# Moving the sums of squares of the three later pre-norms from GpSimd to the Vector engine

A Trainium2 kernel in raw Bass, reviewed for correctness before it was run.

## The reference

~~~python
import jax, jax.numpy as jnp
from jax import lax
import numpy as np
D_MODEL = 2048
BATCH = 1
SEQ = 256
DEPTH = 1
CHUNK = 64
HEAD_DIM = 128
D_MIX = D_MODEL
W_A = 6 * HEAD_DIM
W_B = 6 * HEAD_DIM
N_POOL_GROUPS = 4
POOL_WINDOWS = (2, 4, 8, 16)
G_C = HEAD_DIM
W_C = N_POOL_GROUPS * G_C
D_IN_TOT = 3 * W_A + 2 * W_B + W_C
K_SHORT = 3
K_CONFORMER = 31
K_FFN = 3
D_FF = 5632
RMS_EPS = 1e-6
LN_EPS = 1e-5
def rms_norm(x, g):
    xf = x.astype(jnp.float32)
    y = xf * lax.rsqrt(jnp.mean(xf * xf, axis=-1, keepdims=True) + RMS_EPS)
    return (y * g.astype(jnp.float32)).astype(x.dtype)
def layer_norm(x, g, b):
    xf = x.astype(jnp.float32)
    mu = jnp.mean(xf, axis=-1, keepdims=True)
    var = jnp.mean(jnp.square(xf - mu), axis=-1, keepdims=True)
    y = (xf - mu) * lax.rsqrt(var + LN_EPS)
    return (y * g.astype(jnp.float32) + b.astype(jnp.float32)).astype(x.dtype)
def causal_depthwise_conv(x, w):
    k, c = w.shape
    return lax.conv_general_dilated(
        x, w[:, None, :].astype(x.dtype),
        window_strides=(1,), padding=[(k - 1, 0)],
        dimension_numbers=("NWC", "WIO", "NWC"),
        feature_group_count=c)
def trailing_mean_minus_self(x, window):
    s = x.shape[1]
    xf = x.astype(jnp.float32)
    c = jnp.cumsum(xf, axis=1)
    c_shift = jnp.pad(c, ((0, 0), (window, 0), (0, 0)))[:, :s]
    counts = jnp.minimum(jnp.arange(1, s + 1, dtype=jnp.float32), float(window))[None, :, None]
    return ((c - c_shift) / counts - xf).astype(x.dtype)
def short_gated_conv_mixer(u_a, conv_w):
    b_gate, c_gate, v = jnp.split(u_a, 3, axis=-1)
    return b_gate * causal_depthwise_conv(c_gate * v, conv_w)
def conformer_conv_mixer(u_b, conv_w, conv_b, ln_g, ln_b):
    val, gate = jnp.split(u_b, 2, axis=-1)
    glu = val * jax.nn.sigmoid(gate)
    y = causal_depthwise_conv(glu, conv_w) + conv_b
    y = layer_norm(y, ln_g, ln_b)
    return jax.nn.silu(y)
def multiscale_pool_mixer(u_c, pool_w, pool_scale):
    bsz, s, _ = u_c.shape
    groups = u_c.reshape(bsz, s, N_POOL_GROUPS, G_C)
    pooled = jnp.stack(
        [trailing_mean_minus_self(groups[:, :, gi], w) for gi, w in enumerate(POOL_WINDOWS)],
        axis=2)
    mixed = jnp.einsum("bsgc,gcd->bsgd", pooled, pool_w)
    return mixed.reshape(bsz, s, W_C) * pool_scale
def conv_gated_mlp(h, w_up, conv_w, conv_b, w_down):
    up = h @ w_up
    up = causal_depthwise_conv(up, conv_w) + conv_b
    gate, val = jnp.split(up, 2, axis=-1)
    return (jax.nn.silu(gate) * val) @ w_down
def first_inputs(seed: int = 0) -> dict:
    key = jax.random.key(seed)
    ks = jax.random.split(key, 20)
    f32 = jnp.float32
    nrm = lambda k, shape, scale: jax.random.normal(k, shape, f32) * scale
    gain = lambda k, shape: 1.0 + 0.05 * jax.random.normal(k, shape, f32)
    return {
        "x": jax.random.normal(ks[0], (BATCH, SEQ, D_MODEL), f32),
        "norm_mix_pre": gain(ks[1], (DEPTH, D_MODEL)),
        "norm_mix_post": gain(ks[2], (DEPTH, D_MODEL)),
        "norm_ffn_pre": gain(ks[3], (DEPTH, D_MODEL)),
        "norm_ffn_post": gain(ks[4], (DEPTH, D_MODEL)),
        "w_in": nrm(ks[5], (DEPTH, D_MODEL, D_IN_TOT), D_MODEL ** -0.5),
        "conv_a_w": nrm(ks[6], (DEPTH, K_SHORT, W_A), K_SHORT ** -0.5),
        "conv_b_w": nrm(ks[7], (DEPTH, K_CONFORMER, W_B), K_CONFORMER ** -0.5),
        "conv_b_bias": nrm(ks[8], (DEPTH, W_B), 0.01),
        "ln_b_gain": gain(ks[9], (DEPTH, W_B)),
        "ln_b_bias": nrm(ks[10], (DEPTH, W_B), 0.01),
        "pool_w": nrm(ks[11], (DEPTH, N_POOL_GROUPS, G_C, G_C), G_C ** -0.5),
        "pool_scale": 1.0 + 0.1 * jax.random.normal(ks[12], (DEPTH, W_C), f32),
        "w_out": nrm(ks[13], (DEPTH, D_MIX, D_MODEL), D_MIX ** -0.5),
        "w_up": nrm(ks[14], (DEPTH, D_MODEL, 2 * D_FF), D_MODEL ** -0.5),
        "conv_ffn_w": nrm(ks[15], (DEPTH, K_FFN, 2 * D_FF), K_FFN ** -0.5),
        "conv_ffn_bias": nrm(ks[16], (DEPTH, 2 * D_FF), 0.01),
        "w_down": nrm(ks[17], (DEPTH, D_FF, D_MODEL), D_FF ** -0.5),
    }
def first_block(x, norm_mix_pre, norm_mix_post, norm_ffn_pre, norm_ffn_post,
              w_in, conv_a_w, conv_b_w, conv_b_bias, ln_b_gain, ln_b_bias,
              pool_w, pool_scale, w_out, w_up, conv_ffn_w, conv_ffn_bias, w_down):
    for l in range(DEPTH):
        h = rms_norm(x, norm_mix_pre[l])
        u = h @ w_in[l]
        u_a = u[..., :3 * W_A]
        u_b = u[..., 3 * W_A:3 * W_A + 2 * W_B]
        u_c = u[..., 3 * W_A + 2 * W_B:]
        y_a = short_gated_conv_mixer(u_a, conv_a_w[l])
        y_b = conformer_conv_mixer(u_b, conv_b_w[l], conv_b_bias[l], ln_b_gain[l], ln_b_bias[l])
        y_c = multiscale_pool_mixer(u_c, pool_w[l], pool_scale[l])
        y = jnp.concatenate([y_a, y_b, y_c], axis=-1) @ w_out[l]
        x = x + rms_norm(y, norm_mix_post[l])
        h = rms_norm(x, norm_ffn_pre[l])
        f = conv_gated_mlp(h, w_up[l], conv_ffn_w[l], conv_ffn_bias[l], w_down[l])
        x = x + rms_norm(f, norm_ffn_post[l])
    return x
M_HEADS = 4
M_HEAD_DIM = 256
M_WIDTH = M_HEADS * M_HEAD_DIM
M_CHUNK = 128
CONV_WIDTH = 4
A_HEADS = 8
A_HEAD_DIM = 128
A_WIDTH = A_HEADS * A_HEAD_DIM
MOBA_BLOCK = 256
MOBA_TOPK = 3
Q_BLOCK = 128
ROPE_THETA = 10000.0
D_FF_2 = 4 * D_MODEL
NORM_EPS = 1e-6
SPLITS = (M_WIDTH, M_WIDTH, M_WIDTH, M_WIDTH, M_HEADS, M_HEADS,
          A_WIDTH, A_WIDTH, A_WIDTH, D_MODEL, D_MODEL)
IN_COLS = 4 * M_WIDTH + 2 * M_HEADS + 3 * A_WIDTH + 2 * D_MODEL
def rmsnorm(x, w):
    xf = x.astype(jnp.float32)
    y = xf * lax.rsqrt(jnp.mean(xf * xf, axis=-1, keepdims=True) + NORM_EPS)
    return (y * w.astype(jnp.float32)).astype(x.dtype)
def split_cols(u):
    outs, start = [], 0
    for width in SPLITS:
        outs.append(u[..., start:start + width])
        start += width
    return outs
def to_heads(u, n_heads):
    B, S, C = u.shape
    return u.reshape(B, S, n_heads, C // n_heads).transpose(0, 2, 1, 3)
def causal_depthwise_conv_2(u, w, b):
    S = u.shape[1]
    up = jnp.pad(u, ((0, 0), (CONV_WIDTH - 1, 0), (0, 0)))
    out = b
    for j in range(CONV_WIDTH):
        out = out + w[j] * up[:, j:j + S]
    return out
def apply_rope(x, positions):
    D = x.shape[-1]
    inv_freq = 1.0 / (ROPE_THETA ** (jnp.arange(0, D, 2, dtype=jnp.float32) / D))
    ang = positions.astype(jnp.float32)[..., None] * inv_freq
    ang = jnp.concatenate([ang, ang], axis=-1)[:, None]
    xf = x.astype(jnp.float32)
    x1, x2 = xf[..., :D // 2], xf[..., D // 2:]
    rot = jnp.concatenate([-x2, x1], axis=-1)
    return (xf * jnp.cos(ang) + rot * jnp.sin(ang)).astype(x.dtype)
def mlstm_chunkwise(q, k, v, i_pre, f_pre):
    B, H, S, D = q.shape
    L = M_CHUNK
    NC = S // L
    f32 = jnp.float32
    q = q.astype(f32).reshape(B, H, NC, L, D)
    k = (k.astype(f32) * (D ** -0.5)).reshape(B, H, NC, L, D)
    v = v.astype(f32).reshape(B, H, NC, L, D)
    log_f = jax.nn.log_sigmoid(f_pre.astype(f32)).reshape(B, H, NC, L)
    log_i = i_pre.astype(f32).reshape(B, H, NC, L)
    b = jnp.cumsum(log_f, axis=-1)
    F = b[..., -1]
    w = F[..., None] - b + log_i
    m_loc = jnp.max(w, axis=-1)
    e = jnp.exp(w - m_loc[..., None])
    C_loc = jnp.einsum('bhclv,bhclk->bhcvk', v * e[..., None], k)
    n_loc = jnp.einsum('bhcl,bhclk->bhck', e, k)
    def step(carry, xs):
        C, n, m = carry
        Fc, Cl, nl, ml = xs
        m_new = jnp.maximum(Fc + m, ml)
        a = jnp.exp(Fc + m - m_new)
        g = jnp.exp(ml - m_new)
        C_new = a[..., None, None] * C + g[..., None, None] * Cl
        n_new = a[..., None] * n + g[..., None] * nl
        return (C_new, n_new, m_new), (C, n, m)
    init = (jnp.zeros((B, H, D, D), f32), jnp.zeros((B, H, D), f32), jnp.zeros((B, H), f32))
    xs = (jnp.moveaxis(F, 2, 0), jnp.moveaxis(C_loc, 2, 0),
          jnp.moveaxis(n_loc, 2, 0), jnp.moveaxis(m_loc, 2, 0))
    _, (C_prev, n_prev, m_prev) = lax.scan(step, init, xs)
    C_prev = jnp.moveaxis(C_prev, 0, 2)
    n_prev = jnp.moveaxis(n_prev, 0, 2)
    m_prev = jnp.moveaxis(m_prev, 0, 2)
    a_log = b + m_prev[..., None]
    d_log = b[..., :, None] - b[..., None, :] + log_i[..., None, :]
    causal = jnp.tril(jnp.ones((L, L), dtype=bool))
    d_log = jnp.where(causal, d_log, -jnp.inf)
    m_t = jnp.maximum(a_log, jnp.max(d_log, axis=-1))
    s_ts = jnp.einsum('bhctd,bhcsd->bhcts', q, k) * jnp.exp(d_log - m_t[..., None])
    inter = jnp.exp(a_log - m_t)
    num = (inter[..., None] * jnp.einsum('bhcvk,bhctk->bhctv', C_prev, q)
           + jnp.einsum('bhcts,bhcsv->bhctv', s_ts, v))
    den = inter * jnp.einsum('bhck,bhctk->bhct', n_prev, q) + jnp.sum(s_ts, axis=-1)
    h = num / jnp.maximum(jnp.abs(den), jnp.exp(-m_t))[..., None]
    return h.reshape(B, H, S, D)
def moba_attention(q, k, v):
    B, H, S, D = q.shape
    BS = MOBA_BLOCK
    NB = -(-S // BS)
    K_SEL = min(MOBA_TOPK, NB)
    pad = NB * BS - S
    kp = jnp.pad(k, ((0, 0), (0, 0), (0, pad), (0, 0))).reshape(B, H, NB, BS, D)
    vp = jnp.pad(v, ((0, 0), (0, 0), (0, pad), (0, 0))).reshape(B, H, NB, BS, D)
    k_mean = jnp.mean(kp.astype(jnp.float32), axis=3)
    scale = D ** -0.5
    NQB = S // Q_BLOCK
    blk_ids = jnp.arange(NB)
    b_idx = jnp.arange(B)[:, None, None, None]
    h_idx = jnp.arange(H)[None, :, None, None]
    n_sel = K_SEL * BS
    def one_block(qb):
        start = qb * Q_BLOCK
        qf = lax.dynamic_slice_in_dim(q, start, Q_BLOCK, axis=2).astype(jnp.float32)
        own = start // BS
        gate = jnp.einsum('bhqd,bhnd->bhqn', qf, k_mean)
        gate = jnp.where(blk_ids < own, gate, -jnp.inf)
        _, sel = lax.top_k(gate, K_SEL)
        valid = jnp.arange(K_SEL) < own
        k_sel = kp[b_idx, h_idx, sel].astype(jnp.float32)
        v_sel = vp[b_idx, h_idx, sel].astype(jnp.float32)
        s_sel = jnp.einsum('bhqd,bhqnkd->bhqnk', qf, k_sel) * scale
        s_sel = jnp.where(valid[:, None], s_sel, -jnp.inf).reshape(B, H, Q_BLOCK, n_sel)
        k_own = lax.dynamic_index_in_dim(kp, own, axis=2, keepdims=False).astype(jnp.float32)
        v_own = lax.dynamic_index_in_dim(vp, own, axis=2, keepdims=False).astype(jnp.float32)
        s_own = jnp.einsum('bhqd,bhkd->bhqk', qf, k_own) * scale
        q_pos = start + jnp.arange(Q_BLOCK)
        k_pos = own * BS + jnp.arange(BS)
        s_own = jnp.where(k_pos[None, :] <= q_pos[:, None], s_own, -jnp.inf)
        p = jax.nn.softmax(jnp.concatenate([s_sel, s_own], axis=-1), axis=-1)
        o = (jnp.einsum('bhqm,bhqmd->bhqd', p[..., :n_sel],
                        v_sel.reshape(B, H, Q_BLOCK, n_sel, D))
             + jnp.einsum('bhqk,bhkd->bhqd', p[..., n_sel:], v_own))
        return o.astype(q.dtype)
    out = lax.map(one_block, jnp.arange(NQB))
    return jnp.moveaxis(out, 0, 2).reshape(B, H, S, D)
def second_inputs(seed: int = 0) -> dict:
    key = jax.random.key(seed)
    ks = jax.random.split(key, 16)
    f32 = jnp.float32
    def gain(k, n):
        return 1.0 + 0.05 * jax.random.normal(k, (DEPTH, n), f32)
    def dense(k, fan_in, fan_out):
        return jax.random.normal(k, (DEPTH, fan_in, fan_out), f32) * (fan_in ** -0.5)
    x = jax.random.normal(ks[0], (BATCH, SEQ, D_MODEL), f32)
    positions = jnp.broadcast_to(jnp.arange(SEQ, dtype=jnp.int32), (BATCH, SEQ))
    f_bias = (jnp.linspace(3.0, 6.0, M_HEADS, dtype=f32)[None, :]
              + 0.1 * jax.random.normal(ks[6], (DEPTH, M_HEADS), f32))
    return {
        'x': x,
        'positions': positions,
        'norm_mix_pre': gain(ks[1], D_MODEL),
        'w_in': dense(ks[2], D_MODEL, IN_COLS),
        'conv_w': jax.random.normal(ks[3], (DEPTH, CONV_WIDTH, 2 * M_WIDTH), f32) * (CONV_WIDTH ** -0.5),
        'conv_b': 0.01 * jax.random.normal(ks[4], (DEPTH, 2 * M_WIDTH), f32),
        'i_bias': 0.1 * jax.random.normal(ks[5], (DEPTH, M_HEADS), f32),
        'f_bias': f_bias,
        'mlstm_norm': gain(ks[7], M_WIDTH),
        'w_branch_m': dense(ks[8], M_WIDTH, D_MODEL),
        'w_branch_a': dense(ks[9], A_WIDTH, D_MODEL),
        'w_out': dense(ks[10], D_MODEL, D_MODEL),
        'norm_mix_post': gain(ks[11], D_MODEL),
        'norm_ffn_pre': gain(ks[12], D_MODEL),
        'w_up': dense(ks[13], D_MODEL, D_FF_2),
        'w_down': dense(ks[14], D_FF_2, D_MODEL),
        'norm_ffn_post': gain(ks[15], D_MODEL),
    }
def second_block(x, positions, norm_mix_pre, w_in, conv_w, conv_b, i_bias, f_bias, mlstm_norm,
              w_branch_m, w_branch_a, w_out, norm_mix_post, norm_ffn_pre, w_up, w_down,
              norm_ffn_post):
    dt = x.dtype
    B, S, _ = x.shape
    for l in range(DEPTH):
        xn = rmsnorm(x, norm_mix_pre[l])
        proj = jnp.einsum('bsd,dc->bsc', xn, w_in[l])
        mq, mk, mv, mo, mi, mf, aq, ak, av, g_m, g_a = split_cols(proj)
        qk = jax.nn.silu(causal_depthwise_conv_2(jnp.concatenate([mq, mk], axis=-1),
                                               conv_w[l], conv_b[l]))
        mq_h = to_heads(qk[..., :M_WIDTH], M_HEADS)
        mk_h = to_heads(qk[..., M_WIDTH:], M_HEADS)
        mv_h = to_heads(mv, M_HEADS)
        i_pre = jnp.transpose(mi + i_bias[l], (0, 2, 1))
        f_pre = jnp.transpose(mf + f_bias[l], (0, 2, 1))
        h = mlstm_chunkwise(mq_h, mk_h, mv_h, i_pre, f_pre)
        h = h * lax.rsqrt(jnp.mean(h * h, axis=-1, keepdims=True) + NORM_EPS)
        h = h.transpose(0, 2, 1, 3).reshape(B, S, M_WIDTH) * mlstm_norm[l].astype(jnp.float32)
        h_m = (h * jax.nn.sigmoid(mo.astype(jnp.float32))).astype(dt)
        aq_h = apply_rope(to_heads(aq, A_HEADS), positions)
        ak_h = apply_rope(to_heads(ak, A_HEADS), positions)
        av_h = to_heads(av, A_HEADS)
        o_a = moba_attention(aq_h, ak_h, av_h)
        h_a = o_a.transpose(0, 2, 1, 3).reshape(B, S, A_WIDTH)
        y_m = jnp.einsum('bsc,cd->bsd', h_m, w_branch_m[l])
        y_a = jnp.einsum('bsc,cd->bsd', h_a, w_branch_a[l])
        merged = jax.nn.sigmoid(g_m) * y_m + jax.nn.sigmoid(g_a) * y_a
        mix_out = jnp.einsum('bsd,de->bse', merged, w_out[l])
        x = x + rmsnorm(mix_out, norm_mix_post[l])
        hn = rmsnorm(x, norm_ffn_pre[l])
        u = jnp.square(jax.nn.relu(jnp.einsum('bsd,df->bsf', hn, w_up[l])))
        y = jnp.einsum('bsf,fd->bsd', u, w_down[l])
        x = x + rmsnorm(y, norm_ffn_post[l])
    return x
def setup_inputs(seed=0):
    out = dict(first_inputs(seed))
    for name, value in second_inputs(seed + 1).items():
        if name != "x":
            out[name + "_2"] = value
    return out
def reference(
    x, norm_mix_pre, norm_mix_post, norm_ffn_pre, norm_ffn_post, w_in, conv_a_w, conv_b_w,
    conv_b_bias, ln_b_gain, ln_b_bias, pool_w, pool_scale, w_out, w_up, conv_ffn_w,
    conv_ffn_bias, w_down, positions_2, norm_mix_pre_2, w_in_2, conv_w_2, conv_b_2, i_bias_2,
    f_bias_2, mlstm_norm_2, w_branch_m_2, w_branch_a_2, w_out_2, norm_mix_post_2,
    norm_ffn_pre_2, w_up_2, w_down_2, norm_ffn_post_2,
):
    x = first_block(
        x, norm_mix_pre, norm_mix_post, norm_ffn_pre, norm_ffn_post, w_in, conv_a_w, conv_b_w,
        conv_b_bias, ln_b_gain, ln_b_bias, pool_w, pool_scale, w_out, w_up, conv_ffn_w,
        conv_ffn_bias, w_down,
    )
    return second_block(
        x, positions_2, norm_mix_pre_2, w_in_2, conv_w_2, conv_b_2, i_bias_2, f_bias_2,
        mlstm_norm_2, w_branch_m_2, w_branch_a_2, w_out_2, norm_mix_post_2, norm_ffn_pre_2,
        w_up_2, w_down_2, norm_ffn_post_2,
    )
_drawn_inputs = setup_inputs
def setup_inputs(seed=0):
    import zlib
    import numpy as np
    out = dict(_drawn_inputs(seed))
    spreads = {}
    factors = {'conv_b_bias': 3.851,
     'ln_b_bias': 8.0,
     'conv_ffn_bias': 5.149,
     'conv_b_2': 8.0,
     'i_bias_2': 64.0}
    for name, (base, spread) in spreads.items():
        noise = np.random.default_rng([zlib.crc32(name.encode()), seed]).standard_normal(out[name].shape)
        drawn = base * np.exp(spread * noise) if base else spread * noise
        out[name] = __import__('jax').numpy.asarray(drawn.astype(out[name].dtype))
    for name, factor in factors.items():
        out[name] = (out[name] * factor).astype(out[name].dtype)
    return out
~~~

## The kernel before

This version passed the check below.

Parts that the change does not touch are left out, as marked.

~~~python
def plan(shapes):
    off, at = {}, 0
    for name, n in shapes:
        off[name] = at
        at += n
    return off, at
PARAM_COLUMNS = [
    ("norm_mix_pre", 16), ("norm_mix_post", 16), ("norm_ffn_pre", 16), ("norm_ffn_post", 16),
    ("norm_mix_pre_2", 16), ("norm_mix_post_2", 16), ("norm_ffn_pre_2", 16), ("norm_ffn_post_2", 16),
    ("conv_a_w", 3 * 6), ("conv_b_w", 31 * 6), ("conv_b_bias", 6), ("ln_b_gain", 6), ("ln_b_bias", 6),
    ("pool_scale", 4), ("conv_ffn_w", 3 * 88), ("conv_ffn_bias", 88),
    ("conv_w_2", 4 * 16), ("conv_b_2", 16), ("mlstm_norm_2", 8), ("gate_bias", 2),
    ("pool_w", 4 * 128),
]
CONST_COLUMNS = [
    ("identity", 128), ("ones", 128), ("keep", 128), ("masked", 128), ("select", 4 * 128),
    ("pool_first", 4 * 16), ("inv_freq", 1), ("epsilon", 3), ("half_pi", 1), ("sign", 1),
]
def turn_parts():
    import math
    import numpy as np
    first = 6.28125
# ... lines 23 to 45 left out
def build(nc, xT, params, consts, positions, w_in, w_out, w_up, w_down,
# ... lines 47 to 52 left out
    ALU, ACT, AX = mybir.AluOpType, mybir.ActivationFunctionType, mybir.AxisListType
    T = 256
    D = 2048
    KT = D // 128
    FF1, FF2 = 5632, 8192
    RAW_SLOTS, SPLIT_SLOTS = 4, 4
    PARAM, N_PARAM = plan(PARAM_COLUMNS)
    CONST, N_CONST = plan(CONST_COLUMNS)
    LO_CREDIT = 2 * RAW_SLOTS
    USED_CREDIT = SPLIT_SLOTS
    PAIR_CREDIT = 4
    ctx = ExitStack()
    with ctx:
# ... lines 66 to 86 left out
        ACT_SPLIT = top[0]
# ... lines 88 to 99 left out
        REGION = 32 * 1024 + 64
        C = region(REGION)
# ... lines 102 to 150 left out
        ps = ctx.enter_context(nc.psum_tensor("ps", [128, 8, 512], f32))
# ... lines 152 to 159 left out
        def sem(name):
            return ctx.enter_context(nc.semaphore(name))
# ... lines 162 to 264 left out
        MERGE_FIRST = (0, 4, 8, 12, 16, 18, 20, 22)
        MERGE_LAST = (3, 7, 11, 15, 17, 19, 21, 23)
        (N_PRE1, N_LN, N_POST1, N_PREF1, N_POSTF1, N_PRE2, N_HEAD) = range(7)
        N_POST2, N_PREF2, N_POSTF2 = (N_HEAD + 4 + n for n in range(3))
        SUMMED = {e: n for n, e in enumerate(
            (N_PRE1, N_POST1, N_PREF1, N_POSTF1, N_PRE2, N_POST2, N_PREF2, N_POSTF2))}
        PRE = {e: n for n, e in enumerate((N_PRE1, N_PREF1, N_PRE2, N_PREF2))}
        POST = {e: n for n, e in enumerate((N_POST1, N_POSTF1, N_POST2, N_POSTF2))}
        NORM_BANK = {N_POSTF1: 0, N_POSTF2: 0}
        FIRST_TWO = [(n % 2, n // 2) for n in range(8)]
        SUMMED_BEFORE = {e: max((f + 1 for f in SUMMED if f < e), default=0) for e in SUMMED}
        ADDED_BEFORE = {e: sum(8 if f in PRE else 6 for f in SUMMED if f < e) for e in SUMMED}
        ROOTS = {e: n for n, e in enumerate(
            (N_PRE1, N_LN, N_POST1, N_POSTF1, *(N_HEAD + h for h in range(4)), N_POST2, N_POSTF2))}
        M_PE, M_ACT, M_DVE = (0, 5, 10), (3, 4, 8, 10, 13, 15), (3, 5, 9, 14, 16)
        A_PE = ((2, 6, 9), (4, 9, 12))
        A_ACT, A_DVE = ((5, 6, 9, 12), (7, 8, 12, 15)), ((5, 7, 13), (7, 9, 16))
        GATE_COLUMNS = 14
        BOUNDARY_SPLITS = {3: 4, 4: 5, 5: 6, 6: 7}
        GAINED = 6
        POOL_PAIRS = 3
        MEAN_SUM, CENTER, SQUARE, VAR_SUM, VAR_ROOT, VAR_SCALE, LN_TANH, LN_SILU, LN_HI, LN_LO = (
            55, 58, 59, 61, 64, 65, 66, 67, 68, 69)
        TAP_PIECES = 39
        TAP_PIECES_3 = 21
        ROUND = 1.5 * 2.0 ** 23
        PI_BELOW = 3.1415925
        TURN_PARTS = turn_parts()
# ... lines 293 to 295 left out
        NARROW, WIDE = 4, 8
# ... lines 297 to 310 left out
        END = M2 + 4 * 8 * WIDE
# ... lines 312 to 339 left out
        SHORT = [(0, 0), (0, 1), (0, 2), (0, 3), (1, 0), (1, 1), (1, 2), (1, 3), (0, 4), (0, 5), (1, 4), (1, 5)]
# ... lines 341 to 364 left out
        def _(sp):
            GAINS = PARAM["conv_a_w"]
# ... lines 367 to 450 left out
            for q in (3, 0, 4, 1, 5, 6, 2, 7):
                if q < POOL_PAIRS:
                    sp.wait_ge(pool_x_ready, q + 1)
                else:
                    sp.wait_ge(x_ready, 16 * POST[N_POSTF2] + q - POOL_PAIRS + 1)
                sp.dma_start(outT[:, 2 * q:2 * q + 2, :], x[:, 2 * q:2 * q + 2, :]).then_inc(stored, 16)
            sp.wait_ge(stored, 8 * 16)
        @block.tensor
        def _(pe):
# ... lines 460 to 507 left out
            def sum_norm(norm):
                pe.wait_ge(squares_added, ADDED_BEFORE[norm] + 8)
                sum_channels([square_sum[:, 0, :]], 7, stat_summed)
            def closing_chunk(norm, n, q, bank, rhs, pieces=8):
# ... lines 512 to 514 left out
                total = ps[:, NORM_BANK.get(norm, 7), 0:T]
                pe.wait_ge(squares_added, ADDED_BEFORE[norm] + 6)
                nc.tensor.matmul(total, ones, square_sum[:, 0, :], start=True, stop=False)
                piece_by_bank(n.plus(pieces - 1), pieces - 1, range(bank, bank + 4), rhs, pieces, closing=True)
                for r in range(2):
                    pe.wait_ge(squares_ready, 8 * SUMMED[norm] + 6 + r + 1)
                    for t in range(2):
                        last = nc.tensor.matmul(total, ones, squares[:, r, t, :], start=False, stop=(r + t == 2))
                last.then_inc(stat_summed, 1)
            def chunk_after_sum(norm, n, q, bank, rhs):
                sum_norm(norm)
# ... lines 526 to 720 left out
        def _(act):
# ... lines 722 to 744 left out
            def square(norm, q, ready, value, source):
# ... lines 746 to 750 left out
                else:
                    act.wait_ge(squares_added, ADDED_BEFORE[norm] + max(q - 2, 1))
                nc.scalar.activation(squares[:, s % 2, :, :], source[:, 2 * q:2 * q + 2, :],
                                     ACT.Square).then_inc(squares_ready, 1)
            def take_root(norm, channels, times=1):
                act.wait_ge(stat_summed, norm + 1)
                at_least(act, scale_ready, ROOTS[norm])
                eps = K("epsilon", {1: 0, 2: 2}[times] if norm != N_LN else 1)
# ... lines 759 to 763 left out
            def load_table(norm):
                at_least(act, scale_ready, ROOTS[norm])
                nc.scalar.activation(root[:, 0:1], ones[:, 0:1], ACT.Sqrt).then_inc(table_loaded, 1)
                act.wait_ge(table_loaded, POST[norm] + 1)
            def high_pair(norm, gain, q, ready, value):
                for k in range(2 * q, 2 * q + 2):
# ... lines 770 to 868 left out
            def gain_pair(norm, q, y):
                gain = {N_POST1: "norm_mix_post", N_POSTF1: "norm_ffn_post", N_POST2: "norm_mix_post_2",
                        N_POSTF2: "norm_ffn_post_2"}[norm]
                act.wait_ge(squares_ready, 8 * SUMMED[norm] + q + 1)
                for k in range(2 * q, 2 * q + 2):
                    nc.scalar.activation(y[:, k, :], y[:, k, :], ACT.Copy, scale=P(gain, k)).then_inc(y_gained, 1)
# ... lines 875 to 888 left out
            def last_chunk(n0, q0, pieces, norm, y, next_piece=None, flip=0):
# ... lines 890 to 893 left out
                for r in range(2):
                    wide_end(Step(q0 + 6), 4 * (1 - flip), Step(n0 + 4 * pieces - 1), r,
                             half=None if r else POST[norm] + 1)
                for r in range(2):
                    y_squares(norm, q0, 6 + r, y)
            def post_and_pre(post, pre, gain, next_piece):
                split(Step(next_piece + 3))
                take_root(post, D)
                for q in range(8):
                    if q in BOUNDARY_SPLITS:
                        split(Step(next_piece + BOUNDARY_SPLITS[q]))
                    high_pair(pre, gain, q, x_ready, 16 * POST[post] + 2 * q + 1)
                    square(pre, q, x_ready, 16 * POST[post] + 2 * q + 2, x)
            def first_pools(n):
                first_mixer(n)
# ... lines 909 to 979 left out
            last_chunk(down1[-1], qdown1[-1], 2 * n, N_POSTF1, y, W2)
            post_and_pre(N_POSTF1, N_PRE2, "norm_mix_pre_2", W2)
            def gate_rows(n):
                if n == 11:
# ... lines 984 to 1000 left out
            def chunk_end_2(c, o):
# ... lines 1002 to 1015 left out
                elif o == 7 and kind in ("q", "k"):
                    is_k = int(kind == "k")
                    act.wait_ge(qk_convolved, 2 * h + is_k + 1)
                    nc.scalar.activation(squares[:, is_k, :, :], (q_m, k_m)[is_k][:, :, :], ACT.Tanh, scale=0.5
                                         ).then_inc(qk_tanh, 1)
                elif o == 5 and kind == "o":
# ... lines 1022 to 1079 left out
            for n in range(7, 4 * 28):
                if n > 7:
                    split(Step(piece2(n)))
                else:
                    act.wait_ge(forget_loaded, 16)
                    for p in range(2):
                        split(Step(G2 + p))
                    take_pre_root(N_PRE2)
                second_mixer(n)
            def merge_end(c, turn, o):
# ... lines 1090 to 1092 left out
                elif o == 5 and c < 4:
                    gate = (gate_pair, squares)[c // 2][:, c % 2, :, :]
                    combined(q)
                    nc.scalar.activation(gate, gate, ACT.Tanh, scale=0.5).then_inc(merge_tanh, 1)
# ... lines 1097 to 1122 left out
            for g in range(4):
                for c in range(4):
                    for p in range(8):
                        if g or c or p > 7:
                            split(Step(M2 + 64 * g + 8 * c + p))
                        if (g, c, p) == (0, 1, 2):
# ... lines 1129 to 1136 left out
            gain_pair(N_POSTF2, 6, y)
            take_root(N_POSTF2, D)
            gain_pair(N_POSTF2, 7, y)
        @block.gpsimd
        def _(pool):
            nc.gpsimd.memset(glu[:, :, 0:30], 0.0).then_inc(cleared, 1)
            nc.gpsimd.memset(cv[:, :, 0:2], 0.0).then_inc(cleared, 1)
            nc.gpsimd.memset(pool_in[:, :, 0:16], 0.0).then_inc(cleared, 1)
            def sum_squares(norm):
                at_least(pool, stat_summed, SUMMED_BEFORE[norm])
                for q in range(1, 8 if norm in PRE else 6):
                    pool.wait_ge(squares_ready, 8 * SUMMED[norm] + q + 1)
                    if q > 1:
                        pool.wait_ge(squares_added, ADDED_BEFORE[norm] + q - 1)
                    nc.gpsimd.tensor_tensor(square_sum[:, :, :],
                                            square_sum[:, :, :] if q > 1 else squares[:, 0, :, :],
                                            squares[:, q % 2, :, :], ALU.add).then_inc(squares_added, 1)
                pool.wait_ge(squares_added, ADDED_BEFORE[norm] + (7 if norm in PRE else 5))
                nc.gpsimd.tensor_tensor(square_sum[:, 0, :], square_sum[:, 0, :], square_sum[:, 1, :], ALU.add
                                        ).then_inc(squares_added, 1)
            def fold_six(tiles, fold):
                nc.gpsimd.tensor_tensor(square_sum[:, :, :], tiles[:, 0:2, :], tiles[:, 2:4, :], ALU.add
                                        ).then_inc(pool_step, 1)
                pool.wait_ge(pool_step, 2 * fold + 1)
                nc.gpsimd.tensor_tensor(square_sum[:, :, :], square_sum[:, :, :], tiles[:, 4:6, :], ALU.add
                                        ).then_inc(pool_step, 1)
                pool.wait_ge(pool_step, 2 * fold + 2)
                nc.gpsimd.tensor_tensor(square_sum[:, 0, :], square_sum[:, 0, :], square_sum[:, 1, :], ALU.add
                                        ).then_inc(ln_folded, 1)
            def long_convolution():
                for k in range(1, 31):
                    pool.wait_ge(tap_ready, 2 * k + 2)
                    at_least(pool, taps_added, k - 1)
                    nc.gpsimd.tensor_tensor(conv_b[:, 4:6, :], conv_b[:, 4:6, :], gate_pair[:, k % 2, :, :], ALU.add
                                            ).then_inc(taps_added, 1)
            for norm in SUMMED:
                sum_squares(norm)
                if norm == N_PRE1:
                    long_convolution()
                    pool.wait_ge(stat_summed, 1)
                    pool.wait_ge(conv_b_ready, 6)
                    fold_six(conv_b, 0)
                    pool.wait_ge(mean_summed, 1)
                    pool.wait_ge(ln_squared, 3)
                    fold_six(ln_squares, 1)
                elif norm == N_POST1:
                    nc.gpsimd.memset(up_in[:, :, 0:2], 0.0).then_inc(cleared, 1)
                elif norm == N_PRE2:
                    nc.gpsimd.memset(qk_in[:, :, 0:3], 0.0).then_inc(cleared, 1)
            pool.wait_ge(scale_ready, ROOTS[N_POSTF2] + 1)
            pool.wait_ge(x_settled, 24)
            for q in range(POOL_PAIRS):
                pair = slice(2 * q, 2 * q + 2)
                pool.wait_ge(y_gained, 2 * GAINED * POST[N_POSTF2] + 2 * q + 2)
                nc.gpsimd.tensor_tensor(y[:, pair, :], y[:, pair, :], bcast(scale[:, :]), ALU.mult
                                        ).then_inc(y_scaled, 1)
                pool.wait_ge(y_scaled, q + 1)
                nc.gpsimd.tensor_tensor(x[:, pair, :], x[:, pair, :], y[:, pair, :], ALU.add
                                        ).then_inc(pool_x_ready, 1)
        @block.vector
        def _(dve):
            class Taken:
                def __init__(self):
                    self.count = Step(0)
                def one(self):
                    self.count = self.count.plus(1)
                    return 1
                def all(self, but=0):
                    return self.count.value(-but)
                def enter(self, i, start, rate):
                    self.outside, self.rate, self.start = self.count, rate, start
                    self.count = self.inside = self.count.plus(-start * rate).along(i, rate)
                def leave(self, end):
                    assert self.count.base - self.inside.base == self.rate, self.count.base - self.inside.base
                    self.count = self.outside.plus((end - self.start) * self.rate)
            steps = Taken()
            def tt(out, a, b, op):
                return nc.vector.tensor_tensor(out, a, b, op)
            def stt(out, a, scalar, b, op0, op1):
                return nc.vector.scalar_tensor_tensor(out=out, in0=a, scalar=scalar, in1=b, op0=op0, op1=op1)
            def split(n):
                block_n = Step(n.base // 2, terms=tuple((i, r // 2) for i, r in n.terms))
                slot, half = block_n.slot(RAW_SLOTS), 1024 * (n.base % 2)
                dve.wait_ge(hi_ready, n.value(1))
                tt(w_lo[:, n.slot(SPLIT_SLOTS), :], raw[:, slot, half:half + 1024],
                   w_hi[:, n.slot(SPLIT_SLOTS), :].bitcast(f32), ALU.subtract).then_inc(lo_ready, 1)
            def combine(q, bank, out, tiles=2, by=None):
                dve.wait_ge(low_ready, q.value(1))
                ins = tt(out, ps[:, bank:bank + tiles, 0:T], low[:, q.slot(2), 0:tiles, :], ALU.add)
                if by is not None:
                    ins.then_inc(vector_step, steps.one())
                    dve.wait_ge(vector_step, steps.all())
                    ins = tt(out, out, bcast(by[:, :], tiles), ALU.mult)
                ins.then_inc(pair_combined, 1)
            def combined(q):
# ... lines 1232 to 1236 left out
                nc.vector.reciprocal(out[:, :], root[:, :]).then_inc(scale_ready, 1)
                dve.wait_ge(scale_ready, ROOTS[norm] + 1)
            def make_floor(post):
                stt(pre_scale[:, :], root[:, :], 1e-6, root[:, :], ALU.mult, ALU.mult).then_inc(floor_ready, 1)
            def take_mean(norm):
                dve.wait_ge(floor_ready, PRE[norm])
                dve.wait_ge(stat_summed, norm + 1)
                stt(pre_scale[:, :], ps[:, 7, 0:T], 1 / D, pre_scale[:, :], ALU.mult, ALU.add).then_inc(mean_ready, 1)
            def make_pre_scale(norm):
                dve.wait_ge(root_ready, norm + 1)
                nc.vector.reciprocal(pre_scale[:, :], pre_scale[:, :]).then_inc(pre_scaled, 1)
                dve.wait_ge(pre_scaled, PRE[norm])
            def settle_pair(norm, q):
                dve.wait_ge(squares_ready, 8 * SUMMED[norm] + q + 1)
                tt(x[:, 2 * q:2 * q + 2, :], x[:, 2 * q:2 * q + 2, :], bcast(scale[:, :]), ALU.mult
                   ).then_inc(x_settled, 1)
            def scale_pair(y, q):
                tt(y[:, 2 * q:2 * q + 2, :], y[:, 2 * q:2 * q + 2, :], bcast(scale[:, :]), ALU.mult
                   ).then_inc(vector_step, steps.one())
            def weigh(k, tiles):
                tt(x[:, k:k + tiles, :], x[:, k:k + tiles, :], bcast(root[:, :], tiles), ALU.mult
                   ).then_inc(x_weighed, tiles)
            def add_y(post, y, gain, k, tiles):
                dve.wait_ge(x_weighed, 16 * POST[post] + k + tiles)
                if k < 2 * GAINED:
                    dve.wait_ge(y_gained, 2 * GAINED * POST[post] + k + tiles)
                    tt(x[:, k:k + tiles, :], x[:, k:k + tiles, :], y[:, k:k + tiles, :], ALU.add
                       ).then_inc(x_ready, tiles)
                else:
                    for t in range(k, k + tiles):
                        stt(x[:, t, :], y[:, t, :], P(gain, t), x[:, t, :], ALU.mult, ALU.add).then_inc(x_ready, 1)
            def finish_pair(q):
                dve.wait_ge(vector_step, steps.all(but=int(q < 7)))
                dve.wait_ge(y_gained, 2 * GAINED * POST[N_POSTF2] + 2 * q + 2)
                tt(x[:, 2 * q:2 * q + 2, :], x[:, 2 * q:2 * q + 2, :], y[:, 2 * q:2 * q + 2, :], ALU.add
                   ).then_inc(x_ready, 1)
            def pre_pair(norm, gain, q):
                for k in range(2 * q, 2 * q + 2):
                    dve.wait_ge(norm_hi, 16 * PRE[norm] + k + 1)
                    low_half(h_split[:, k, T:2 * T], x[:, k, :], P(gain, k), h_split[:, k, 0:T]).then_inc(h_ready, 1)
            dve.sem_inc(lo_ready, LO_CREDIT)
            dve.sem_inc(pair_combined, PAIR_CREDIT)
            dve.wait_ge(gains_loaded, 16)
            for i in range(4):
                dve.wait_ge(x_loaded[i], 16)
                for q in (2 * i, 2 * i + 1):
                    pre_pair(N_PRE1, "norm_mix_pre", q)
                for p in (2 * i, 2 * i + 1):
                    split(Step(W1 + p))
            dve.wait_ge(small_loaded, 32)
            def tap_b(j, k):
                if k == 0:
                    dve.wait_ge(glu_ready, j + 1)
                    dve.wait_ge(cleared, 3)
                for t in range(2 * j, 2 * j + 2):
                    weight = P("conv_b_w", 6 * k + t)
                    window = glu[:, t, k:k + T]
                    if k == 0:
                        ins = nc.vector.tensor_scalar(conv_b[:, t, :], window, weight, None, ALU.mult)
                    else:
                        dve.wait_ge(vector_step, steps.all(but=1))
                        ins = stt(conv_b[:, t, :], window, weight, conv_b[:, t, :], ALU.mult, ALU.add)
                    if (k, t) == (30, 2 * j + 1):
                        ins.then_inc(taps_done, 1)
                    else:
                        ins.then_inc(vector_step, steps.one())
            def chunk_end_1(c, o):
                kind, j = CHUNKS1[c]
                q, bank = Step(qW1 + c), 2 * (c % 2)
                if o == 4:
                    out = {"val": val_b, "gate": tanh_b, "b": b_gate, "c": c_gate, "v": conv_a}.get(kind)
                    if kind == "pool":
                        at_least(dve, pooled_ready, j)
                        out = pool_in[:, :, 16:16 + T]
# ... lines 1311 to 1317 left out
                elif kind == "v" and o == 4:
                    combined(q)
                    tt(cv[:, :, 2:2 + T], c_gate[:, :, :], conv_a[:, :, :], ALU.mult).then_inc(cv_ready, 1)
                elif kind == "v" and o == 6:
                    for k in (1, 0):
# ... lines 1323 to 1328 left out
                    dve.wait_ge(vector_step, steps.all())
                    tt(conv_a[:, :, :], conv_a[:, :, :], b_gate[:, :, :], ALU.mult).then_inc(a_mixed, 1)
                elif kind == "v" and o == 8:
                    dve.wait_ge(a_hi, j + 1)
                    tt(act_split[:, 2 * j:2 * j + 2, T:2 * T], conv_a[:, :, :],
                       act_split[:, 2 * j:2 * j + 2, 0:T].bitcast(f32), ALU.subtract).then_inc(a_split, 1)
                elif kind == "pool" and o in (4, 5):
                    if o == 4:
                        combined(q)
                        at_least(dve, pool_summed, j)
                    pool_tile(j, o - 4)
            def pool_tile(j, t):
                g = 2 * j + t
                source = pool_in[:, t, :]
                for s in range(g + 1):
                    w, out = 1 << s, pool_sum[:, s % 2, :]
                    dve.wait_ge(vector_step, steps.all())
                    tt(out[:, 2 * w - 1:16 + T], source[:, 2 * w - 1:16 + T],
                       source[:, w - 1:16 + T - w], ALU.add).then_inc(vector_step, steps.one())
                    source = out
                dve.wait_ge(vector_step, steps.all())
                w = 2 << g
                tt(pooled[:, t, 0:16], source[:, 16:32], K("pool_first", 16 * g, 16), ALU.mult
                   ).then_inc(vector_step, steps.one())
                stt(pooled[:, t, 16:T], source[:, 32:16 + T], 1 / w, pool_in[:, t, 32:16 + T],
                    ALU.mult, ALU.subtract).then_inc(vector_step, steps.one())
                dve.wait_ge(vector_step, steps.all(but=1))
                last = tt(pooled[:, t, 0:16], pooled[:, t, 0:16], pool_in[:, t, 16:32], ALU.subtract)
                if t:
                    last.then_inc(pooled_ready, 1)
                else:
                    last.then_inc(vector_step, steps.one())
            def layer_norm(n):
# ... lines 1362 to 1368 left out
                for j in range(3):
                    pair = conv_b[:, 2 * j:2 * j + 2, :]
                    if n == VAR_SCALE + j:
                        dve.wait_ge(ln_squared, j + 1)
                        tt(pair, pair, bcast(scale[:, :]), ALU.mult).then_inc(ln_scaled, 1)
                    if n == LN_SILU + j:
                        dve.wait_ge(ln_tanh, j + 1)
# ... lines 1376 to 1388 left out
            def first_mixer(n):
                if n == 9:
                    make_scale(N_PRE1, pre_scale)
                ends_1(n, chunk_end_1)
                if 13 <= n < 13 + TAP_PIECES:
                    for m in range(62 * (n - 13) // TAP_PIECES, 62 * (n - 12) // TAP_PIECES):
                        tap_b(m // 31, m % 31)
                layer_norm(n)
            for n in range(4 * 17):
                if n > 7:
                    split(Step(W1 + n))
                first_mixer(n)
            def y_pair(g, q, bank, y, n):
                if g == 0:
                    combine(q, bank, y[:, 2 * n:2 * n + 2, :])
                    return
                combine(q, bank, scaled[:, n % 2, :, :])
                combined(q)
                tt(y[:, 2 * n:2 * n + 2, :], y[:, 2 * n:2 * n + 2, :], scaled[:, n % 2, :, :], ALU.add
                   ).then_inc(y_summed, 1)
            def out_product(n0, q0, pieces, g, y, before, between=lambda n: None, flip=0, settled=None):
                for n in range(4 * pieces):
                    split(Step(n0 + n))
                    between(n0 + n)
                    before(n)
                    for c, r in out_ends(pieces, n):
                        y_pair(g, Step(q0 + 2 * c + r), 4 * ((c + flip) % 2) + 2 * r, y, 2 * c + r)
                    if settled is not None and 10 <= n < 26 and n % 2 == 0:
                        settle_pair(settled, (n - 10) // 2)
            def last_chunk(q0, g, y, next_piece=None, flip=0):
                if next_piece is not None:
                    for p in range(3):
                        split(Step(next_piece + p))
                for r in range(2):
                    y_pair(g, Step(q0 + 6 + r), 4 * (1 - flip) + 2 * r, y, 6 + r)
            def post_and_pre(post, y, post_gain, pre, pre_gain, next_piece):
                split(Step(next_piece + 3))
                at_least(dve, x_settled, 8 * POST[post])
                dve.wait_ge(root_ready, post + 1)
                for k in range(2):
                    weigh(k, 1)
                    add_y(post, y, post_gain, k, 1)
                for q in range(8):
                    pre_pair(pre, pre_gain, q)
                    if q < 7:
                        weigh(2 * q + 2, 2)
                        add_y(post, y, post_gain, 2 * q + 2, 2)
                    if q in BOUNDARY_SPLITS:
                        split(Step(next_piece + BOUNDARY_SPLITS[q]))
                make_floor(post)
            def first_pools(n):
                first_mixer(n)
                if n == O1 + 5:
                    pool_end(0)
                elif n == O1 + 9:
                    pool_end(1)
            out_product(O1, qO1, 8, 0, y, before=lambda p: None, between=first_pools, flip=1)
            last_chunk(qO1, 0, y, M1, flip=1)
            post_and_pre(N_POST1, y, "norm_mix_post", N_PREF1, "norm_ffn_pre", M1)
            def taps_ffn(chunk, r, half, out, last_signal):
                for k in (1, 0):
                    for t in range(2 * r, 2 * r + 2):
                        weight = P("conv_ffn_w", chunk.times(4).value(88 * k + 44 * half + t))
                        if k:
                            dve.wait_ge(conv_started, chunk.times(8).value(4 * half + t + 1))
                        else:
                            dve.wait_ge(vector_step, steps.all(but=1))
                        ins = stt(out[:, t, :], up_in[:, t, k:k + T], weight, out[:, t, :], ALU.mult, ALU.add)
                        if last_signal is not None and (k, t) == (0, 2 * r + 1):
                            ins.then_inc(last_signal, 1)
                        else:
                            ins.then_inc(vector_step, steps.one())
            def gate_end(q0, chunk, p):
                if p in (3, 4):
                    r = p - 3
                    combine(q0.plus(r), 2 * r, up_in[:, 2 * r:2 * r + 2, 2:2 + T], by=pre_scale)
                if p in (5, 6):
                    taps_ffn(chunk, p - 5, 0, gate_conv, conv_done)
            def at2(k):
                return slice(k, k + 2) if isinstance(k, int) else bass.ds(k, 2)
            def split_hidden(u, r, k, scale):
                dve.wait_ge(unit_hi, u + 1)
                low_half(act_split[:, at2(k), T:2 * T], gate_conv[:, 2 * r:2 * r + 2, :], scale,
                         act_split[:, at2(k), 0:T]).then_inc(unit_split, 1)
            def val_end(q0, chunk, first, p):
                if p in (3, 4):
                    r = p - 3
                    combine(q0.plus(2 + r), 4 + 2 * r, up_in[:, 2 * r:2 * r + 2, 2:2 + T], by=pre_scale)
                if p in (5, 6):
# ... lines 1478 to 1483 left out
                    dve.wait_ge(vector_step, steps.all())
                    tt(gate_conv[:, pair, :], gate_conv[:, pair, :], val_conv[:, pair, :], ALU.mult
                       ).then_inc(units_ready, 1)
                if p in (7, 8):
# ... lines 1488 to 1523 left out
            last_chunk(qdown1[-1], 2, y, W2)
            post_and_pre(N_POSTF1, y, "norm_ffn_post", N_PRE2, "norm_mix_pre_2", W2)
            def gate_rows():
                combine(Step(qG2), 4, scaled[:, 0, 0:1, :], tiles=1, by=pre_scale)
# ... lines 1528 to 1535 left out
            def gate_sums():
                dve.wait_ge(row_step, 3)
                dve.wait_ge(vector_step, steps.all())
                tt(row_m[0:4, :], row_m[0:4, :], row_g[0:4, :], ALU.subtract).then_inc(vector_step, steps.one())
                dve.wait_ge(vector_step, steps.all())
                one = ones[0:4, 0:1].to_broadcast([4, T])
                nc.vector.tensor_tensor_scan(row_n[0:4, :], one, row_m[0:4, :], 0.0, ALU.mult, ALU.add
                                             ).then_inc(vector_step, steps.one())
                dve.wait_ge(vector_step, steps.all())
                tt(row_g[0:4, :], row_i[0:4, :], row_n[0:4, :], ALU.subtract).then_inc(vector_step, steps.one())
                dve.wait_ge(vector_step, steps.all())
                nc.vector.tensor_tensor_scan(row_m[0:4, :], one, row_g[0:4, :], 0.0, ALU.mult, ALU.max
# ... lines 1548 to 1572 left out
            def chunk_end_2(c, o):
# ... lines 1574 to 1602 left out
                elif o == 8 and kind in ("q", "k"):
                    out = (q_m, k_m)[is_k]
                    dve.wait_ge(qk_tanh, 2 * h + is_k + 1)
                    stt(out[:, :, :], squares[:, is_k, :, :], 1.0, out[:, :, :], ALU.add, ALU.mult
                        ).then_inc(qk_ready, 1)
                elif o == 5 and kind in ("aq", "ak"):
# ... lines 1609 to 1612 left out
                    for lo_, hi_ in ((0, 64), (64, 0)):
                        for t in range(2):
                            tt(scaled[lo_:lo_ + 64, 0, t, :], a[hi_:hi_ + 64, t, :],
                               sin[hi_:hi_ + 64, :], ALU.mult).then_inc(vector_step, steps.one())
                    dve.wait_ge(vector_step, steps.all())
                    tt(a[:, :, :], a[:, :, :], bcast(cos[:, :]), ALU.mult).then_inc(vector_step, steps.one())
                    dve.wait_ge(vector_step, steps.all())
                    tt(a[:, :, :], a[:, :, :], scaled[:, 0, :, :], ALU.add).then_inc(rope_ready, 1)
            def mlstm(h, stage):
                if stage == 0:
# ... lines 1623 to 1629 left out
                elif stage == 1:
                    dve.wait_ge(decay_ready, h + 1)
                    for cols in (slice(0, 128), slice(256, 384)):
                        tt(decay[:, cols], decay[:, cols], K("keep", 0, 128), ALU.mult
                           ).then_inc(vector_step, steps.one())
                    dve.wait_ge(vector_step, steps.all())
# ... lines 1636 to 1638 left out
                elif stage == 2:
                    dve.wait_ge(den_ready, 2 * h + 2)
                    tt(den_m[:, 0, :], den_m[:, 0, :], den_m[:, 1, :], ALU.max).then_inc(vector_step, steps.one())
                    dve.wait_ge(vector_step, steps.all())
                    nc.vector.reciprocal(den_m[:, 0, :], den_m[:, 0, :]).then_inc(vector_step, steps.one())
                    dve.wait_ge(vector_step, steps.all())
                    tt(h_m[:, :, :], ps[:, 5, :].rearrange("p (a t) -> p a t", a=2), bcast(den_m[:, 0, :]), ALU.mult
                       ).then_inc(m_divided, 1)
                elif stage == 3:
                    make_scale(N_HEAD + h)
                    dve.wait_ge(m_squared, h + 1)
                    tt(h_m[:, :, :], h_m[:, :, :], bcast(scale[:, :]), ALU.mult).then_inc(vector_step, steps.one())
                    dve.wait_ge(o_ready, h + 1)
                    dve.wait_ge(vector_step, steps.all())
# ... lines 1653 to 1659 left out
            def attention(t, stage):
# ... lines 1661 to 1685 left out
                else:
                    dve.wait_ge(a_hi_2, t + 1)
                    tt(act_split[:, 8 + t, T:2 * T], ps[:, 7, 0:T], act_split[:, 8 + t, 0:T].bitcast(f32),
                       ALU.subtract).then_inc(a_split_2, 1)
            def second_mixer(n):
# ... lines 1691 to 1707 left out
            for n in range(7, 4 * 28):
                if n > 7:
                    split(Step(piece2(n)))
                else:
                    for p in range(2):
                        split(Step(G2 + p))
                    take_mean(N_PRE2)
                    make_pre_scale(N_PRE2)
                if n == 12:
                    make_scale(N_POSTF1)
                elif 14 <= n < 30 and n % 2 == 0:
                    settle_pair(N_PRE2, (n - 14) // 2)
                second_mixer(n)
            def merge_end(c, turn, o):
# ... lines 1722 to 1728 left out
                if o == 4:
# ... lines 1730 to 1737 left out
                    if branch:
                        dve.wait_ge(vector_step, steps.all())
                        tt(scaled[:, 0, :, :], scaled[:, 0, :, :], out, ALU.add).then_inc(merge_summed, 1)
                elif o == 6 and branch:
                    j = turn.times(2).plus(half)
# ... lines 1743 to 1787 left out
            make_scale(N_POSTF2)
            dve.wait_ge(y_gained, 2 * GAINED * POST[N_POSTF2] + 2 * POOL_PAIRS + 2)
            scale_pair(y, POOL_PAIRS)
            for q in range(POOL_PAIRS, 8):
                if q < 7:
                    dve.wait_ge(y_gained, 2 * GAINED * POST[N_POSTF2] + 2 * q + 4)
                    scale_pair(y, q + 1)
                finish_pair(q)
_WEIGHTS = ["w_in", "w_out", "w_up", "w_down", "w_in_2", "w_branch_m_2", "w_branch_a_2", "w_out_2",
# ... lines 1797 to 1829 left out
def kernel(**inputs):
# ... lines 1831 to 1842 left out
    aps = [nc.dram_tensor(name, a.shape, mybir.dt.from_np(a.dtype), kind="ExternalInput").ap()
           for name, a in arrays.items()]
    out = nc.dram_tensor("outT", (128, 16, 256), mybir.dt.float32, kind="ExternalOutput").ap()
# ... lines 1846 to 1849 left out
~~~

## The change

At the three boundaries between sublayers, the running sum of the squares that feed the next pre-norm is taken off GpSimd. The Vector engine now makes it inside `post_and_pre`, one pair behind the low halves it is already computing, and folds the two columns at the end. GpSimd keeps the sums for the first norm and the post-norms, and a wait on `stat_summed` holds its clearing of `qk_in` at the right point. The semaphore `squares_added` keeps its numbering, so ACT and PE are unchanged.

~~~diff
--- before.py
+++ after.py
@@ -1169,9 +1169,10 @@
                     at_least(pool, taps_added, k - 1)
                     nc.gpsimd.tensor_tensor(conv_b[:, 4:6, :], conv_b[:, 4:6, :], gate_pair[:, k % 2, :, :], ALU.add
                                             ).then_inc(taps_added, 1)
             for norm in SUMMED:
-                sum_squares(norm)
+                if norm == N_PRE1 or norm in POST:
+                    sum_squares(norm)
                 if norm == N_PRE1:
                     long_convolution()
                     pool.wait_ge(stat_summed, 1)
                     pool.wait_ge(conv_b_ready, 6)
@@ -1181,8 +1182,9 @@
                     fold_six(ln_squares, 1)
                 elif norm == N_POST1:
                     nc.gpsimd.memset(up_in[:, :, 0:2], 0.0).then_inc(cleared, 1)
                 elif norm == N_PRE2:
+                    pool.wait_ge(stat_summed, N_PRE2 + 1)
                     nc.gpsimd.memset(qk_in[:, :, 0:3], 0.0).then_inc(cleared, 1)
             pool.wait_ge(scale_ready, ROOTS[N_POSTF2] + 1)
             pool.wait_ge(x_settled, 24)
             for q in range(POOL_PAIRS):
@@ -1269,8 +1271,13 @@
                 dve.wait_ge(vector_step, steps.all(but=int(q < 7)))
                 dve.wait_ge(y_gained, 2 * GAINED * POST[N_POSTF2] + 2 * q + 2)
                 tt(x[:, 2 * q:2 * q + 2, :], x[:, 2 * q:2 * q + 2, :], y[:, 2 * q:2 * q + 2, :], ALU.add
                    ).then_inc(x_ready, 1)
+            def add_squares(norm, q):
+                dve.wait_ge(squares_ready, 8 * SUMMED[norm] + q + 1)
+                dve.wait_ge(squares_added, ADDED_BEFORE[norm] + q - 1)
+                tt(square_sum[:, :, :], square_sum[:, :, :] if q > 1 else squares[:, 0, :, :], squares[:, q % 2, :, :],
+                   ALU.add).then_inc(squares_added, 1)
             def pre_pair(norm, gain, q):
                 for k in range(2 * q, 2 * q + 2):
                     dve.wait_ge(norm_hi, 16 * PRE[norm] + k + 1)
                     low_half(h_split[:, k, T:2 * T], x[:, k, :], P(gain, k), h_split[:, k, 0:T]).then_inc(h_ready, 1)
@@ -1427,15 +1434,21 @@
                 dve.wait_ge(root_ready, post + 1)
                 for k in range(2):
                     weigh(k, 1)
                     add_y(post, y, post_gain, k, 1)
+                dve.wait_ge(stat_summed, SUMMED_BEFORE[pre])
                 for q in range(8):
                     pre_pair(pre, pre_gain, q)
+                    if q > 1:
+                        add_squares(pre, q - 1)
                     if q < 7:
                         weigh(2 * q + 2, 2)
                         add_y(post, y, post_gain, 2 * q + 2, 2)
                     if q in BOUNDARY_SPLITS:
                         split(Step(next_piece + BOUNDARY_SPLITS[q]))
+                add_squares(pre, 7)
+                dve.wait_ge(squares_added, ADDED_BEFORE[pre] + 7)
+                tt(square_sum[:, 0, :], square_sum[:, 0, :], square_sum[:, 1, :], ALU.add).then_inc(squares_added, 1)
                 make_floor(post)
             def first_pools(n):
                 first_mixer(n)
                 if n == O1 + 5:
~~~

## The check

The check is the build for the chip, then a run in the instruction-level simulator with its race detector on. The run must end, and the outputs must be finite and agree with the reference within bounds. The ways it can end:

A. it passes
B. a data race: two accesses to the same memory (SBUF, PSUM or DRAM) that nothing orders, a PSUM bank conflict among them
C. a semaphore race: a wait that different increments can meet, or an increment or clear that is not ordered with a wait and can change what the wait sees
D. deadlock or hang: instructions wait on each other for ever, whether the build finds the cycle, the simulator stops, or the run times out
E. NaN or inf turns up in an output or on the way
F. wrong values: finite, but they differ from the reference by more than the check allows
G. a read of memory that was never written or still holds another tile's data, or an access out of bounds
H. the build refuses the kernel: no space, an operand or instruction that the hardware rules do not allow, or a check of the builder such as low-precision accumulation
I. the chip stops the program with an error

## The review, before the run

**Counts on `squares_added`.** `ADDED_BEFORE` reserves 8 for a pre-norm and 6 for a post-norm. In the new DVE loop `add_squares(pre, q - 1)` runs for q = 2..7, which gives pairs 1..6. Pair 7 follows the loop, then the fold. That is 7 + 1 = 8 increments, so the PE's wait for `ADDED_BEFORE[norm] + 8` is met exactly. GpSimd skips N_PREF1, N_PRE2 and N_PREF2 and still makes 8 for N_PRE1 and 6 for each post-norm. Nothing is counted twice or lost.

**Two engines incrementing one semaphore.** This is the first suspicion.
- GpSimd to DVE: DVE waits `stat_summed >= SUMMED_BEFORE[pre]`, which is 3, 5 and 11, each equal to post + 1. The PE raises that value only after waiting for the post-norm's sixth increment, so all of GpSimd's increments are ordered before DVE's first.
- DVE to GpSimd: `sum_squares` of the next post-norm starts with `at_least(pool, stat_summed, SUMMED_BEFORE[norm])`, which is 4, 6 and 12. The PE raises those after DVE's eighth increment.
- No wait can be met by the wrong engine's increment.

**`square_sum`.** The previous reader is the PE matmul of the post-norm, and the same `stat_summed` wait orders it before DVE's overwrite. Each in-place add waits for the preceding one (`ADDED_BEFORE[norm] + q - 1`). The fold waits for +7 and the PE for +8. Same-engine dependences are therefore covered too.

**`squares`, two slots.** Add 1 reads slots 0 and 1 after `squares_ready` reaches 8·SUMMED + 2. ACT's square q (q ≥ 2) waits for `max(q - 2, 1)` adds, which is exactly when its slot was consumed. Later ACT writes, such as the q/k tanh, come after ACT has waited on work that DVE does after its adds.

**Deadlock.** This is the place that deserves the least trust, because ACT and DVE now wait on each other pair by pair.
- ACT runs high_pair(q), then square(q). DVE runs pre_pair(q), add(q−1), then add_y for pair q+1.
- Square 2 needs add 1. Add 1 follows pre_pair(2), which needs only high_pair(2), issued before square 2. Add 1 itself needs square 1, already issued.
- For q ≥ 3, square(q) needs add(q−2), made in DVE trip q−1, before the add_y that supplies x for high_pair(q). It is already satisfied.
- Add(q−1) needs square(q−1), which ACT issues before high_pair(q), and DVE has just waited for that.
- Add 7 needs square 7, which needs add 5 and all 16 of `x_ready`. Both are reached inside the loop.
- `BOUNDARY_SPLITS` keeps its order on both engines. ACT's square 7 already followed its own last boundary split, so the sum gains no new dependence on PE progress.

**`qk_in` clear.** GpSimd lost the waits that held this memset back, and `pool.wait_ge(stat_summed, N_PRE2 + 1)` replaces them with a later point. That value (6) needs DVE's fold and the PE's sum, neither of which needs this memset. What that value needs from DVE comes in `last_chunk` and `post_and_pre`, before DVE waits on `cleared`, so waiting on `cleared` cannot close a cycle. Any old data under `qk_in` is further out of use than before.

**The `up_in` clear and the final pooled pairs.** The first still follows GpSimd's N_POST1 sum. The second still waits on `scale_ready`, `x_settled` and `y_gained`.

**Operands and numerics.** The shapes, views and add order are those GpSimd used. All operands are full-partition SBUF views, so start quadrants agree. The Vector engine computes in fp32, as the Trainium skill's "VectorE: DVE Perf Modes" page states, so values should not move.

**What is not shown.** The N_POST2 to N_PREF2 boundary on DVE lies in omitted lines. If it did not go through `post_and_pre`, the PE would hang. The helper's general form and `x_settled` reaching 24 (8 for each of three boundaries) both point to three calls.

Chances: A 88%, B 4%, C 2%, D 4%, E 0.5%, F 0.5%, G 0.5%, H 0.5%, I 0%.

Forecast: A

## The result

The version passed the check. It also gave the right result on a Trainium2 chip.

## An earlier try

An earlier version of this change failed with a data race:

~~~text
RaceCondition: Single-core race (core 0)
READ(y_78) without proper synchronization with prior op WRITE(qk_in_83) which is Pool instruction #66, but this READ is only synchronized with Pool instructions through #65.
Prior Instruction I-15778 :  PL Memset out=[dt.float32@qk_in_83_set:[[518, 128], [259, 2], [1, 3]]] mode=Const constant=0  update:S[cleared]++1
Current Instruction I-18157 : DVE TensorTensor wait:S[y_gained]>=13 out=[dt.float32@x_52_set:[[4096, 128], [1, 256]]] in=[dt.float32@x_52_set:[[4096, 128], [1, 256]], dt.float32@y_78_set:[[4096, 128], [1, 256]]] op=AluOpType.add  update:S[x_ready]++1
~~~

From that version to this one:

~~~diff
--- before.py
+++ after.py
@@ -1177,18 +1177,19 @@
                     pool.wait_ge(stat_summed, 1)
                     pool.wait_ge(conv_b_ready, 6)
                     fold_six(conv_b, 0)
                     pool.wait_ge(mean_summed, 1)
                     pool.wait_ge(ln_squared, 3)
                     fold_six(ln_squares, 1)
                 elif norm == N_POST1:
                     nc.gpsimd.memset(up_in[:, :, 0:2], 0.0).then_inc(cleared, 1)
                 elif norm == N_PRE2:
+                    pool.wait_ge(stat_summed, N_PRE2 + 1)
                     nc.gpsimd.memset(qk_in[:, :, 0:3], 0.0).then_inc(cleared, 1)
             pool.wait_ge(scale_ready, ROOTS[N_POSTF2] + 1)
             pool.wait_ge(x_settled, 24)
             for q in range(POOL_PAIRS):
                 pair = slice(2 * q, 2 * q + 2)
                 pool.wait_ge(y_gained, 2 * GAINED * POST[N_POSTF2] + 2 * q + 2)
                 nc.gpsimd.tensor_tensor(y[:, pair, :], y[:, pair, :], bcast(scale[:, :]), ALU.mult
                                         ).then_inc(y_scaled, 1)
                 pool.wait_ge(y_scaled, q + 1)
~~~

## Which parts matter

Each of these was run through the same check:

- the change without its part at lines 1185 to 1185 (from `nc.gpsimd.memset(qk_in[:, :, 0:3], 0.0).then_inc(cleared, 1)`) of the kernel before: failed with a data race ("RaceCondition: Single-core race (core 0) / READ(y_78) without proper synchronization with prior op WRITE(qk_in_83) which is Pool instruction #66, but this READ is only synchronized with Pool instructions through #65. / Prior Instruction I-15778 :  PL Memset out=[dt.float32@qk_in_83_set:[[518, 128], [259, 2], [1, 3]]] mode=Const constant=0  update:S[cleared]++1")
- the change without its part at lines 1438 to 1438 (from `make_floor(post)`) of the kernel before: deadlocked ("DeadlockException: Deadlock detected! / simulate(): machine quiescent with 16 timeline(s) still parked — deadlock: /   core 0 I-12189: parked on SemWait { wait: SyncWait { sync_type: semaphore, id: 126, ant_name: Some("mean_ready"), wait_mode: sem_ge_imm, wait_value: Some(1), wait_reg: None }, receive_overhead_ns: 8 }")

## Why

**What carried the order before.** GpSimd's `sum_squares(N_PRE2)` stood in front of `nc.gpsimd.memset(qk_in[:, :, 0:3], 0.0)`. It waited for `squares_ready` up to the eighth pair. ACT squares pair 7 only once `x_ready` covers all sixteen tiles, so every `add_y` of that boundary had read `y`. No line says that the memset waits for those reads; the sum's waits did that as a side effect. Taking the sum off GpSimd removes them.

**The earlier try decides this.** It lacked only `pool.wait_ge(stat_summed, N_PRE2 + 1)` and failed with a race between the memset of `qk_in` and a DVE read of `y`. The allocation lines are left out, but the message treats the two as overlapping memory. The reader waits for `y_gained` 13, which is 2·6·1 + 0 + 1, so `POST` is 1 and k is 0. That is the first `add_y` in `post_and_pre(N_POSTF1, ...)`. GpSimd had gone from the sum for N_POSTF1 straight to the memset. The run of the change without this part gives the same message.

**Why the new wait is enough.** N_PRE2 is 5, so GpSimd waits for 6. The PE raises that after `squares_added` reaches 28 + 8. The last of the eight increments is DVE's fold, which stands after every `add_y` of that boundary in DVE's order and behind square 7. It adds no cycle: neither DVE's adds nor the PE's sum for N_PRE2 needs this memset in the lines shown.

**The count of eight.** Trips q = 2 to 7 make adds 1 to 6, `add_squares(pre, 7)` makes the seventh and the fold the eighth. The run without the lines before `make_floor(post)` deadlocked. At the first boundary 14 increments come before and six would follow, so 20.

- In code order, DVE leaves `post_and_pre`, and later `take_mean(N_PREF1)`, whose call is among the lines left out, waits for `stat_summed` 4.
- The PE, which alone raises it in the lines shown, is held before that sum at `squares_added` 22.
- No instruction is left to supply the last two. `mean_ready` is raised only after DVE's wait, which fits the one printed waiter, `mean_ready` with value 1.

**One semaphore, two engines.** DVE starts behind `dve.wait_ge(stat_summed, SUMMED_BEFORE[pre])` (3, 5, 11), which follows GpSimd's post-norm increments and the PE's read of `square_sum`. GpSimd's next sum starts behind 4, 6 or 12, which follows DVE's fold. The DVE wait may be redundant: `root_ready` at post + 1 comes from ACT, and `take_root` first waits for the same value. A version without it was not run.

**ACT and DVE in step.** `add_squares(pre, q - 1)` lags one pair, so its square rests on tiles that `add_y` has already supplied. Asking in trip q for pair q + 1 before its `add_y` would make DVE wait for ACT while ACT waits for an `x_ready` that DVE raises later in its own order (not run). ACT's wait for `max(q - 2, 1)` adds protects the two `squares` slots as before.

**Not settled.** No run removes the in-place waits inside `add_squares`. Only one of the sixteen parked timelines is printed, so the PE's stop in the deadlock is derived from the counts.

## On a chip

The simulator's race detector judges the waits that the code contains, and this version also gave the right result on a Trainium2 chip, though one right run does not show that every timing is covered. One place to check for a chip is the in-place chain on `square_sum`: by the Trainium skill's page "VectorE: DVE Perf Modes", back-to-back Vector instructions do not make a same-engine read-after-write safe without a semaphore, and the code has one before each add and before the fold.

## The review in hindsight

The forecast was right. The deciding step for the line that mattered was "GpSimd lost the waits that held this memset back", followed by the point that `stat_summed` 6 lies after DVE's fold. That is what separates this version from the earlier try. The count "7 + 1 = 8" is likewise borne out by the run without the last add and the fold.

One weakness is the weight given to each part. The review called the ACT and DVE handshake "the place that deserves the least trust", while the clear of `qk_in` got a short paragraph ending "Any old data under `qk_in` is further out of use than before". It did not ask which buffer shared that memory. The allocation lines are left out, so `y` could not be named for certain. But the removed `sum_squares(N_PRE2)` waited, through `squares_ready` and `x_ready`, for the reads of `y` among other things, and following that chain would have pointed to `y` as a buffer that the new wait may have to protect.

## What to carry to other kernels

When work moves from one engine to another, list the waits that leave with it and ask what later instructions on the old engine relied on them. Here a memset into memory that overlaps a buffer still being read was ordered only by the waits of the sum in front of it. When a shared counter changes hands, recount its increments per phase against the fixed thresholds of its waiters: leaving out the last two of eight deadlocked.
